# A change to a kernel

A Trainium2 kernel in raw Bass. Each change is traced through the code before it is run; then its result is given, and at the end why.

## The inputs

From the reference program:

~~~python
D_MODEL = 1024
BATCH = 1
SEQ = 256
DEPTH = 2
DEC_BATCH = 8
DEC_SEQ = 8
PAST_LEN = 2048
PAGE_SIZE = 128
N_EVEN = (DEPTH + 1) // 2
N_ODD = DEPTH // 2
NORM_EPS = 1e-6
MLA_HEADS = 8
MLA_NOPE = 64
MLA_ROPE = 32
MLA_V = 64
MLA_Q_RANK = 384
MLA_KV_RANK = 256
MLA_LAT = MLA_KV_RANK + MLA_ROPE
MLA_SCALE = (MLA_NOPE + MLA_ROPE) ** -0.5
ROPE_THETA = 10000.0
Q_BLOCK = 128
RWKV_HEADS = 8
RWKV_HEAD = 64
RWKV_DIM = RWKV_HEADS * RWKV_HEAD
RWKV_W_LORA = 64
RWKV_A_LORA = 64
RWKV_G_LORA = 128
RWKV_PROJ = 3 * RWKV_DIM + RWKV_W_LORA + RWKV_A_LORA + RWKV_G_LORA
RWKV_SPLITS = [RWKV_DIM, 2 * RWKV_DIM, 3 * RWKV_DIM, 3 * RWKV_DIM + RWKV_W_LORA, 3 * RWKV_DIM + RWKV_W_LORA + RWKV_A_LORA]
RWKV_LN_EPS = 64e-5
EVEN_IN = MLA_Q_RANK + MLA_LAT + RWKV_PROJ
EVEN_MIX = MLA_HEADS * MLA_V + RWKV_DIM
GLA_HEADS = 4
GLA_DK = 128
GLA_DV = 256
GLA_KDIM = GLA_HEADS * GLA_DK
GLA_VDIM = GLA_HEADS * GLA_DV
GLA_GATE_RANK = 16
GLA_GATE_NORM = 16.0
GLA_CHUNK = 64
D_FF = 2816
~~~

The reference program's inputs, by name, type and shape:

~~~text
x_prompt: float32 [1, 256, 1024]
x_sample: float32 [8, 8, 1024]
cache_mla: float32 [1, 160, 128, 288]
state_rwkv: float32 [1, 8, 8, 64, 64]
state_rwkv_shift: float32 [1, 8, 1792]
state_gla: float32 [1, 8, 4, 128, 256]
page_table: int32 [8, 16]
norm_mix_even: float32 [1, 1024]
norm_ffn_even: float32 [1, 1024]
w_in_even: float32 [1, 1024, 2464]
mla_q_norm: float32 [1, 384]
mla_kv_norm: float32 [1, 256]
mla_w_uq: float32 [1, 384, 768]
mla_w_uk: float32 [1, 256, 8, 64]
mla_w_uv: float32 [1, 256, 8, 64]
rwkv_mu: float32 [1, 1792]
rwkv_w0: float32 [1, 512]
rwkv_w2: float32 [1, 64, 512]
rwkv_a0: float32 [1, 512]
rwkv_a2: float32 [1, 64, 512]
rwkv_g2: float32 [1, 128, 512]
rwkv_k_k: float32 [1, 8, 64]
rwkv_k_a: float32 [1, 8, 64]
rwkv_r_k: float32 [1, 8, 64]
rwkv_ln_g: float32 [1, 8, 64]
rwkv_ln_b: float32 [1, 8, 64]
w_out_even: float32 [1, 1024, 1024]
ffn_w_gu_even: float32 [1, 1024, 5632]
ffn_w_down_even: float32 [1, 2816, 1024]
norm_mix_odd: float32 [1, 1024]
norm_ffn_odd: float32 [1, 1024]
w_in_odd: float32 [1, 1024, 3088]
gla_a2: float32 [1, 16, 512]
gla_ab: float32 [1, 512]
gla_norm: float32 [1, 4, 256]
w_out_odd: float32 [1, 1024, 1024]
moe_router: float32 [1, 1024, 8]
moe_w_gu: float32 [1, 8, 1024, 7168]
moe_w_down: float32 [1, 8, 3584, 1024]
final_norm: float32 [1024]
~~~

## The kernel

This version passes the check below. Parts that the changes do not touch are left out, as marked.

~~~python
from contextlib import ExitStack
import numpy as np
import concourse.bass as bass
from concourse import mybir
F32 = mybir.dt.float32
F32R = mybir.dt.float32r
I32 = mybir.dt.int32
ALU = mybir.AluOpType
ACT = mybir.ActivationFunctionType
AX_X = mybir.AxisListType.X
P = 128
D = 1024
DC = D // P
SEQ, NB, DS = 256, 8, 8
TOK = SEQ + NB * DS
TILES = [(0, P), (P, P), (2 * P, NB * DS)]
PAST, PAGE = 2048, 128
NPAGE = PAST // PAGE
H = 8
NOPE, ROPE, VD = 64, 32, 64
# ... lines 21 to 32 left out
DFF, DFE = 2816, 3584
# ... lines 34 to 49 left out
def constants():
# ... lines 51 to 54 left out
    f["ones"] = np.ones((P, P))
# ... lines 56 to 93 left out
    f["before"] = (i < j)
# ... lines 95 to 111 left out
def done(eng, ins, sig):
    ins.then_inc(sig.sem, 1)
# ... lines 114 to 116 left out
def model(nc, A, O):
# ... lines 118 to 129 left out
    def sbuf(scope, name, shape, dt=F32):
        names[0] += 1
        return scope.enter_context(nc.sbuf_tensor(f"{name}_{names[0]}", shape, dt))
    with ctx:
        CC, _ = constants()
        consts = sbuf(ctx, "consts", [P, sum(n for _, n in CC.values())])
        def C(name, rows=P, lo=0, hi=None):
            at, n = CC[name]
            return consts[0:rows, at + lo:at + (n if hi is None else hi)]
        vecs = sbuf(ctx, "vecs", [P, NVEC])
        def V(name, k=0, n=1):
            return vecs[:, VEC[name][0] + k:VEC[name][0] + k + n]
        xT = sbuf(ctx, "xT", [P, DC, TOK])
# ... lines 143 to 160 stand in the diff
            jobs = sbuf(mo, "jobs", [1, MAXJOB], I32)
# ... lines 162 to 168 stand in the diff
        for n in (3 * NE + 3, 192, 192, 3 * NE, 3 * NE, 3 * 8, NE, 24, 24, 24, 24, 8, 4):
            r_.append(hrow[:, at:at + n])
            at += n
        assert at <= 768
        r_l9, r_rank, r_mask, r_top = (r_[n].rearrange("p (i e) -> p i e", i=3) for n in (0, 3, 4, 5))
# ... lines 174 to 181 left out
        ps = [ctx.enter_context(nc.psum_tensor(f"bank{b}", [P, 512], F32)) for b in range(8)]
        dve_order, act_order, pool_order, stored = (Signal(ctx.enter_context(nc.semaphore(x))) for x in (
            "dve_order", "act_order", "pool_order", "stored"))
        def dv(v, ins):
            done(v, ins, dve_order)
        def ac(s, ins):
            done(s, ins, act_order)
        def po(g, ins):
            done(g, ins, pool_order)
        def store(eng, dst, src):
            eng.dma_start(dst, src).then_inc(stored.sem, 16)
            stored.n += 16
        def load(eng, dst, src, sig):
            eng.dma_start(dst, src).then_inc(sig.sem, 16)
            sig.n += 16
        class Linear:
            def __init__(self, name, tiles, banks):
                self.full, self.act, self.dve = sem(name + "_full"), sem(name + "_act"), sem(name + "_dve")
                self.tiles, self.banks = tiles, banks
                assert len(banks) % 2 == 0
# ... lines 202 to 223 left out
        def rms_steps(name, src, chunks, gain, dst, width, eps=EPS, bank=7, scratch=None):
            sq_ready, sum_ready, var_ready, rstd_ready = (sem(f"{name}_{x}") for x in ("sq", "sum", "var", "rstd"))
            def dve(v):
                dv(v, v.tensor_tensor(scratch[:, 0:chunks, :], src, src, ALU.mult))
# ... lines 228 to 232 left out
                for k in range(chunks):
                    last = v.scalar_tensor_tensor(out=dst[:, k, :], in0=src[:, k, :], scalar=gain[:, k:k + 1],
                                                  in1=rstd[:, :], op0=ALU.mult, op1=ALU.mult)
                dv(v, last)
            def pe(t):
                t.wait_ge(sq_ready, 1)
                for k in range(chunks):
                    mm = t.matmul(ps[bank][:, 0:TOK], C("ones"), scratch[:, k, :], start=(k == 0), stop=(k == chunks - 1))
# ... lines 241 to 249 left out
        def projection(name, w_dram, pieces, outs, src, norm=None):
            NS, NSP, NBK = 4, 3, 8
            with ExitStack() as st:
# ... lines 253 to 260 left out
                before = [sum(o[4] == outs[n][4] for o in outs[:n]) for n in range(len(outs))]
                def view(buf, slot, i):
                    n = pieces[i][1]
                    return buf[:, slot, 0:DC * n].rearrange("p (c n) -> p c n", c=DC)
# ... lines 265 to 272 left out
                with nc.Block() as block:
# ... lines 274 to 292 left out
                    def _(v):
                        if norm:
                            norm[0](v)
                        for i in range(len(pieces)):
                            if i < 2:
                                part = slice(DC // 2 * i, DC // 2 * (i + 1))
                                dv(v, v.tensor_copy(xhi[:, part, :], src[:, part, :]))
                                v.tensor_tensor(xlo[:, part, :], src[:, part, :], xhi[:, part, :].bitcast(F32), ALU.subtract).then_inc(x_split, 1)
# ... lines 301 to 305 left out
                    def _(t):
                        if norm:
                            norm[1](t)
                        for n, (piece, at, width, tile, _, _) in enumerate(outs):
                            if n == 0 or outs[n - 1][0] != piece:
                                t.wait_ge(split, piece + 1)
                            if n >= NBK:
                                t.wait_ge(taken[outs[n - NBK][4]], before[n - NBK] + 1)
# ... lines 314 to 325 left out
        with ExitStack() as ev:
# ... lines 327 to 330 left out
            with ExitStack() as ml:
# ... lines 332 to 341 left out
                with ExitStack() as st:
                    NS, NSP, NBK = 4, 3, 6
                    flat_h, flat_m = (x[:, :, :].rearrange("p c t -> p (c t)") for x in (hT, mixT))
                    xtok = [flat_h[:, 0:D], flat_h[:, D:2 * D], flat_m[:, 0:D]]
# ... lines 346 to 355 left out
                    ident_in, x_in = sem("ident_in"), [sem(f"x_in{i}") for i in range(3)]
# ... lines 357 to 366 left out
                    def piece_view(buf, slot, i):
                        n = pieces[i][1]
                        return buf[:, slot, 0:DC * n].rearrange("p (c n) -> p c n", c=DC)
                    with nc.Block() as block:
                        @block.sync
                        def _(sp):
                            w = A["w_in_even"][0].rearrange("(c p) n -> p c n", p=P)
                            def load_piece(i):
                                at, n = pieces[i]
                                if i >= NS:
                                    sp.wait_ge(split, i - NS + 1)
                                sp.dma_start(piece_view(ring, i % NS, i), w[:, :, at:at + n]).then_inc(landed[i % NS], 16)
                            sp.dma_start(consts[:, 0:257], A["consts"][:, 0:257]).then_inc(ident_in, 16)
                            for t in range(2):
                                sp.dma_start(xtok[t], A["x_prompt"][0, t * P:(t + 1) * P, :]).then_inc(x_in[t], 16)
                            sp.dma_start(xtok[2][0:64, :], A["x_sample"].rearrange("b t d -> (b t) d")).then_inc(x_in[2], 16)
                            for i in range(2):
                                load_piece(i)
                            load(sp, consts[:, 257:], A["consts"][:, 257:], consts_in)
                            for i in range(2, len(pieces)):
                                load_piece(i)
# ... lines 388 to 398 left out
                        def _(t):
                            t.wait_ge(ident_in, 16)
                            for g in range(6):
                                i, half = g // 2, g % 2
                                if half == 0:
                                    t.wait_ge(x_in[i], 16)
# ... lines 405 to 413 left out
                            for n, (piece, at, width, _) in enumerate(outs):
# ... lines 415 to 417 left out
                                if fresh and piece == SUM2_AT:
                                    t.wait_ge(sq2_ready, 1)
                                    for k in range(3):
                                        t.matmul(ps[6][:, 0:TOK], C("ones"), sq[:, k, :], start=(k == 0), stop=(k == 2))
                                    t.wait_ge(rt_ready, 1)
                                    for k in range(2):
                                        mm = t.matmul(ps[7][:, 0:TOK], C("ones"), sq[:, 3 + k, :], start=(k == 0), stop=(k == 1))
# ... lines 425 to 439 left out
                        def _(s):
# ... lines 441 to 466 left out
                            for i in range(1, len(pieces)):
                                split_hi(i)
                                if i == 1:
                                    s.wait_ge(sum_full, 1)
                                    s.activation(rstd[:, :], ps[7][:, 0:TOK], ACT.Sqrt, bias=C("eps"), scale=1.0 / D).then_inc(rt_ready, 1)
# ... lines 472 to 476 left out
                        def _(v):
# ... lines 478 to 494 left out
                            def take(piece):
                                for n, (p_, _, width, dst) in enumerate(outs):
                                    if p_ == piece:
                                        v.wait_ge(full, n + 1)
                                        ins = v.tensor_tensor(dst, ps[n % NBK][0:width, 0:TOK], rstd[0:width, :], ALU.mult)
                                        ins.then_inc(taken, 1)
# ... lines 501 to 566 left out
                with ExitStack() as qs:
                    qlT = sbuf(qs, "qlT", [P, 2, H, TOK])
                    qpT = sbuf(qs, "qpT", [P, 2, TOK])
                    with ExitStack() as st:
# ... lines 571 to 590 left out
                        with nc.Block() as block:
# ... lines 592 to 761 left out
                            def _(v):
# ... lines 763 to 781 left out
                                src = ps[7][0:2 * ROPE, :].rearrange("p (h b t) -> p b h t", h=H, b=NB)
                                v.tensor_copy(qsp[0:ROPE, 0:NB:2, :].rearrange("p b (h t) -> p b h t", h=H), src[0:ROPE, 0:NB:2])
                                v.tensor_copy(qodd.rearrange("p b (h t) -> p b h t", h=H), src[0:ROPE, 1:NB:2])
                                v.tensor_copy(qsp[ROPE:2 * ROPE, 1:NB:2, :].rearrange("p b (h t) -> p b h t", h=H), src[ROPE:2 * ROPE, 1:NB:2]).then_inc(q_turned, 1)
# ... lines 786 to 1007 left out
            with ExitStack() as rk:
# ... lines 1009 to 1018 left out
                with ExitStack() as st:
# ... lines 1020 to 1036 left out
                    with nc.Block() as block:
# ... lines 1038 to 1143 left out
                        def _(t):
# ... lines 1145 to 1175 left out
                            for n in range(9):
# ... lines 1177 to 1179 left out
                                src = (bF, kF, rwT)[n // 3]
# ... lines 1181 to 1192 left out
                with ExitStack() as st:
# ... lines 1194 to 1198 left out
                    with nc.Block() as block:
                        @block.tensor
                        def _(t):
                            n = xn = tn = dn = 0
                            for i, (lo, r) in enumerate(TILES):
# ... lines 1204 to 1220 left out
                                for li, s_ in enumerate(LEVELS[i]):
                                    lastlev = li == len(LEVELS[i]) - 1
                                    for g in range(2):
                                        t.wait_ge(x_ready, xn - 1 + g)
                                        if li:
                                            t.wait_ge(d_ready, dn - 1 + g)
# ... lines 1227 to 1241 left out
                        def _(v):
                            n = xn = tn = dn = 0
                            for i, (lo, r) in enumerate(TILES):
# ... lines 1245 to 1267 left out
                                for li, s_ in enumerate(LEVELS[i]):
# ... lines 1269 to 1275 left out
                                    for g in range(2):
                                        dn += 1
                                        v.wait_ge(d_full, dn)
# ... lines 1279 to 1284 left out
                with ExitStack() as st:
                    NCH = SEQ // RC
                    YB = (4, 7)
                    ST = sbuf(st, "ST", [P, NCH + 1, 4, RD])
# ... lines 1289 to 1295 left out
                    SN = S0T
# ... lines 1297 to 1305 left out
                    with nc.Block() as block:
                        @block.tensor
                        def _(t):
# ... lines 1309 to 1382 left out
                            for n in range(1 + NB):
                                if n >= 2:
                                    t.wait_ge(o_ready, n - 1)
                                for pr in range(4):
                                    src = ST[:, NCH, pr, :] if n == 0 else SN[:, n - 1, pr, :]
# ... lines 1388 to 1464 left out
        with ExitStack() as od:
            FC, GU, KG, HALF = DFF // P, DFF // 256, DC // 2, 2048
# ... lines 1467 to 1496 left out
            with ExitStack() as st:
# ... lines 1498 to 1502 left out
                dn = [(half, k, min(4, FC - k)) for half in range(2) for k in range(0, FC, 4)]
# ... lines 1504 to 1522 left out
                (hi_ready, split, full, used, dn_full, odd_act, odd_dve, x_added, x_hi, x_split, sq_ready, sum_full, root_ready,
                 m_hi, m_split, mean_full, ysq_ready, var_full, yroot_ready, yr_ready, yr_full, yr_taken, mix_ready,
                 gate_ready, gu_free, sil_ready, prod_ready, hhi_ready, hid_ready) = (sem(x) for x in (
# ... lines 1526 to 1549 left out
                with nc.Block() as block:
# ... lines 1551 to 1580 left out
                    def _(t):
# ... lines 1582 to 1609 left out
                        for i in range(GU0, DN0):
# ... lines 1611 to 1625 left out
                            mm.then_inc(used, 1)
                            if i == GU0:
                                t.wait_ge(sq_ready, 1)
                                t.matmul(ps[7][:, 0:TOK], C("ones"), sq[:, 0, :], start=True, stop=True).then_inc(sum_full, 1)
                        for i in range(DN0, ODD0):
                            half, k0, n = dn[i - DN0]
                            t.wait_ge(split, i + 1)
                            if half == 0:
                                t.wait_ge(gu_free, 2 * (GU - 1))
                                t.wait_ge(hid_ready, k0 + n)
# ... lines 1636 to 1643 left out
                            if k0 + n < FC:
                                mm.then_inc(used, 1)
                        for n, (piece, at, width, tile, _) in enumerate(outs):
# ... lines 1647 to 1690 left out
                            if n == 1:
                                t.wait_ge(sq_ready, 2)
                                t.matmul(ps[0][:, 0:TOK], C("ones"), sq[:, 0, :], start=True, stop=True).then_inc(sum_full, 1)
# ... lines 1694 to 1703 left out
                    def _(s):
# ... lines 1705 to 1709 left out
                        def x_part(k, gain, base):
                            s.wait_ge(x_added, base + k + 1)
# ... lines 1712 to 1727 left out
                        for i in range(3, PIECES):
# ... lines 1729 to 1737 left out
                            if i == 6:
                                s.wait_ge(sum_full, 1)
                                s.activation(rstd[:, :], ps[7][:, 0:TOK], ACT.Sqrt, bias=C("eps"), scale=1.0 / D).then_inc(root_ready, 1)
                            g = (i - 8) // 2
                            if i >= 8 and i % 2 == 0 and g < GU:
                                for j in range(2):
                                    s.wait_ge(gate_ready, 2 * g + j + 1)
                                    s.activation(hT[:, 4 + j, :], hT[:, j, :], ACT.Silu).then_inc(sil_ready, 1)
# ... lines 1746 to 1751 left out
                            if i == ODD0 + 2:
                                s.wait_ge(sum_full, 2)
                                s.activation(rstd[:, :], ps[0][:, 0:TOK], ACT.Sqrt, bias=C("eps"), scale=1.0 / D).then_inc(root_ready, 1)
                            if i == ODD0 + 4:
                                s.wait_ge(ab_ready, 1)
                                ac(s, s.activation(t2, t2, ACT.Exp, scale=-1.0))
                                ac(s, s.activation(t2, t2, ACT.Ln, bias=C("ones")[:, 0:1]))
# ... lines 1759 to 1770 left out
                        for k in range(0, DC, 2):
                            s.wait_ge(*taken(len(outs) - DC + k + 1))
                            ins = s.activation(gS[:, k:k + 2, :], gS[:, k:k + 2, :], ACT.Silu)
                            if k < 6:
                                ac(s, ins)
# ... lines 1776 to 1778 left out
                    def _(v):
# ... lines 1780 to 1783 left out
                        def x_add(m, bank, base):
                            v.tensor_tensor(xT[:, m, :], xT[:, m, :], ps[bank][:, 0:TOK], ALU.add).then_inc(x_added, 1)
                        def x_part(k, gain, base):
                            v.wait_ge(x_hi, base + k + 1)
# ... lines 1788 to 1832 left out
                        for i in range(3, PIECES):
# ... lines 1834 to 1845 left out
                            if gated:
                                b = 4 * (g % 2)
                                v.wait_ge(used, 2 * (g + 1))
# ... lines 1849 to 1872 left out
                            if gated:
                                v.wait_ge(gu_free, 2 * (g + 1))
                                for j in range(2):
                                    v.wait_ge(sil_ready, 2 * g + j + 1)
                                    v.tensor_tensor(hT[:, 6 + j, :], hT[:, 4 + j, :], hT[:, 2 + j, :], ALU.mult).then_inc(prod_ready, 1)
                                for j in range(2):
                                    n = 2 * g + j
                                    v.wait_ge(hhi_ready, n + 1)
                                    v.tensor_tensor(hlo[:, n, :], hT[:, 6 + j, :], hhi[:, n, :].bitcast(F32), ALU.subtract).then_inc(hid_ready, 1)
# ... lines 1882 to 1938 left out
            m_landed = [sem(f"moe_landed{n}") for n in range(NSM)]
            used, jobs_ready = sem("pieces_used"), sem("jobs_ready")
            (f_added, f_sq, f_acc, f_gained, f_sums, f_root, f_rms, f_rows, f_act, f_dve) = (
# ... lines 1942 to 1944 left out
            FORDER = [0, 2, 4, 6, 1, 3, 5, 7]
            flat_ring = m_ring[:, :, :].rearrange("p s n -> p (s n)")
            f_x, f_s = (flat_ring[:, n * DC * TOK:(n + 1) * DC * TOK].rearrange("p (c t) -> p c t", c=DC) for n in range(2))
            f_sum, f_tmp = (flat_ring[:, 2 * DC * TOK + n * TOK:2 * DC * TOK + (n + 1) * TOK] for n in range(2))
            f_r = f_tmp[:, 0:3]
# ... lines 1950 to 1975 stand in the diff
                NS, NSP = 4, 3
                ring2 = sbuf(st, "out_ring", [P, NS, DC * P])
                whi = sbuf(st, "out_w_hi", [P, NSP, DC * P], F32R)
                wlo = sbuf(st, "out_w_lo", [P, NSP, DC * P], F32R)
# ... lines 1980 to 2014 left out
                with nc.Block() as block:
                    @block.sync
                    def _(sp):
# ... lines 2018 to 2025 left out
                        for m in range(4):
                            sp.wait_ge(us_taken, 2 * m + 2)
                            for b in (m, 4 + m):
                                store(sp, O["new_gla_sample"][0, b].rearrange("h k v -> k h v"), Ss[:, b, :, :])
# ... lines 2030 to 2045 stand in the diff
                        rest = sp.value_load(njobs[0:1, 0:1], min_val=1, max_val=7)
                        with sp.Fori(0, rest) as j:
                            load_job(sp.value_load(jobs[0:1, bass.ds(j + STATIC, 1)], min_val=0, max_val=NE - 1), j, STATIC, 0)
                        for i, (lo, r) in enumerate(TILES):
# ... lines 2050 to 2055 left out
                    def _(t):
# ... lines 2057 to 2130 left out
                        for i, (lo, r) in enumerate(TILES):
                            mm = t.matmul(ps[LB[i]][0:r, NE:NE + 1], acc[:, lo:lo + r], C("ones")[:, 0:1], start=True, stop=True)
# ... lines 2133 to 2135 left out
                        def gather(s_, bank):
                            for i, (lo, r) in enumerate(TILES):
                                for y in range(4):
                                    mm = t.matmul(ps[bank][SL * y:SL * y + SL, 0:256], m_sel[0:r, i, SL * s_:SL * s_ + SL], row[0:r, i, 256 * y:256 * (y + 1)],
                                                  start=(i == 0), stop=(i == 2), tile_position=(0, SL * y))
# ... lines 2141 to 2149 left out
                        for i, (lo, r) in enumerate(TILES):
                            for k in range(i + 1):
                                rk_ = TILES[k][1]
                                lhs = C("before", r, 0, r) if k == i else C("ones", rk_, 0, r)
                                t.matmul(ps[1][0:r, i * NE:(i + 1) * NE], lhs, r_mask[0:rk_, k, :], start=(k == 0), stop=(k == i))
                        for k in range(3):
                            rk_ = TILES[k][1]
                            mm = t.matmul(ps[1][:, 3 * NE:4 * NE], C("ones", rk_), r_mask[0:rk_, k, :], start=(k == 0), stop=(k == 2))
# ... lines 2158 to 2160 left out
                        t.sem_inc(used, NSM)
# ... lines 2162 to 2164 left out
                        for s_ in range(SG):
                            gather(s_, 3 + s_)
                        SB, DB = [6, 7, 3, 4], [6, 7, 2]
                        def scatter(z, banks=SB):
                            for s_ in range(SG):
                                for y in range(4):
                                    part = slice(SL * y, SL * y + SL)
                                    mm = t.matmul(ps[banks[y]][:, 0:TOK], Y[part, s_, z * P:(z + 1) * P], selT[part, s_, :], start=(s_ == 0), stop=(s_ == SG - 1), tile_position=(SL * y, 0))
                            mm.then_inc(yo_full, 1)
                        def job(j, base):
                            def count(per, c):
                                return per * j + (per * base + c)
                            again = not (isinstance(j, int) and j == 0)
                            looped = not isinstance(j, int)
                            x_in = m_x[:, 1 if looped else j % 2]
                            def first(a, g, k, s_):
                                if a == 0 and g == 0 and k == 0:
                                    t.wait_ge(x_ready, count(SG, s_ + 1))
                                    if s_ == 0 and again:
                                        t.wait_ge(st_ready, count(SG, 0))
                                    if s_ == 2 and again:
                                        t.wait_ge(y_ready, count(SG, -2))
                            def products(act, banks, k, s_, slot, at, w, start, stop, before=None):
                                for g3 in range(SG):
                                    if before:
                                        before(g3)
                                    for y in range(4):
# ... lines 2192 to 2208 stand in the diff
                                        t.wait_ge(y_ready, count(SG, 0))
# ... lines 2210 to 2217 stand in the diff
                                        t.wait_ge(st_ready, count(SG, 1))
# ... lines 2219 to 2226 stand in the diff
                                        t.wait_ge(st_ready, count(SG, 2 + s_))
# ... lines 2228 to 2249 stand in the diff
                            job(j, 0)
                        t.wait_ge(jobs_ready, 1)
                        rest = t.value_load(njobs[0:1, 0:1], min_val=1, max_val=7)
                        with t.Fori(0, rest) as j:
                            job(j, STATIC)
                        t.wait_ge(y_ready, t.snap(SG * rest + SG * STATIC))
                        t.wait_ge(st_ready, t.snap(SG * rest + SG * STATIC))
                        t.wait_ge(x_ready, t.snap(SG * rest + SG * (STATIC + 1)))
                        for z in range(2):
                            scatter(z, FSB[z])
                        for n, c in enumerate((0, 2, 1, 3, 4, 6, 5, 7)):
                            t.wait_ge(f_gained, FORDER.index(c) + 1)
                            if n == 0:
                                t.wait_ge(f_added, 4)
                            if n == 4:
                                t.wait_ge(f_added, DC)
                            for i, (lo, r) in enumerate(TILES):
# ... lines 2267 to 2276 stand in the diff
                            if i >= NSP:
                                s.wait_ge(full, i - NSP + 1)
                            s.wait_ge(landed[i % NS], 16 * (i // NS + 1))
                            s.activation(whi[:, i % NSP, :], ring2[:, i % NS, :], ACT.Copy).then_inc(hi_ready, 1)
                        def mix_hi(n):
# ... lines 2282 to 2324 left out
                        s.activation(r_rms, r_l9[:, :, NE], ACT.Sqrt, bias=C("eps"), scale=1.0 / D).then_inc(rt_ready, 1)
# ... lines 2326 to 2331 left out
                        for i, (lo, r) in enumerate(TILES):
                            s.activation(gate[0:r, i, 0:NE], gate[0:r, i, 0:NE], ACT.Exp, scale=r_rms[0:r, i:i + 1])
                            ins = s.activation(r_top[0:r, i, 1:2], r_top[0:r, i, 1:2], ACT.Exp, scale=r_rms[0:r, i:i + 1])
                        ins.then_inc(ex_out, 1)
                        def silu_job(j, base):
                            def count(per, c):
                                return per * j + (per * base + c)
# ... lines 2339 to 2358 stand in the diff
                        for j in range(STATIC):
                            silu_job(j, 0)
                        s.wait_ge(jobs_ready, 1)
                        rest = s.value_load(njobs[0:1, 0:1], min_val=1, max_val=7)
                        with s.Fori(0, rest) as j:
                            silu_job(j, STATIC)
# ... lines 2365 to 2369 left out
                        s.wait_ge(f_sums, 1)
                        for i, (lo, r) in enumerate(TILES):
                            last = s.activation(f_r[0:r, i:i + 1], ps[5][0:r, i:i + 1], ACT.Sqrt, bias=C("eps", r), scale=1.0 / D)
# ... lines 2373 to 2378 left out
                    def _(v):
# ... lines 2380 to 2461 left out
                        def row_out(n):
                            v.wait_ge(rh_full, n + 1)
                            i, r = n // 2, TILES[n // 2][1]
                            v.tensor_scalar(row[0:r, i, 512:D], ps[RB[n]][0:r, :], r_rms[0:r, i:i + 1], None, ALU.mult).then_inc(rh_dve, 1)
# ... lines 2466 to 2477 left out
                        for s_ in range(SG):
# ... lines 2479 to 2482 left out
                        dv(v, v.tensor_tensor_scan(r_order, C("ones", P, 0, 24), r_over, 0.0, ALU.mult, ALU.add))
                        dv(v, v.tensor_scalar(njobs[0:1, 0:1], r_order[0:1, 23:24], float(NE - STATIC), None, ALU.add))
# ... lines 2485 to 2514 left out
                            last.then_inc(yo_added, 1)
                        def hidden_job(j, base):
                            def count(per, c):
                                return per * j + (per * base + c)
# ... lines 2519 to 2533 stand in the diff
                                    y_add(z, count(2, z - 1))
                            for k, (lo, r) in enumerate(TILES):
                                last = v.tensor_scalar(selg[0:r, k, :, :].rearrange("p s (y t) -> p s y t", t=SL),
                                                       C("slots", r).rearrange("p (s o t) -> p s o t", o=1, t=SL).to_broadcast([r, SG, 4, SL]),
                                                       slotno[0:r, k, column(j, base)], gate[0:r, k, column(j, base)], ALU.is_equal, ALU.mult)
                            last.then_inc(selg_ready, 1)
# ... lines 2540 to 2554 stand in the diff
                        for j in range(STATIC):
                            hidden_job(j, 0)
                        rest = v.value_load(njobs[0:1, 0:1], min_val=1, max_val=7)
                        with v.Fori(0, rest) as j:
                            hidden_job(j, STATIC)
                        for n, c in enumerate(FORDER):
                            if n % 4 == 0:
                                v.wait_ge(yo_full, v.snap(2 * rest + (2 * STATIC - 1 + n // 4)))
                            v.tensor_tensor(xT[:, c, :], xT[:, c, :], ps[FSB[n // 4][n % 4]][:, 0:TOK], ALU.add).then_inc(f_added, 1)
                            if n == 2:
                                v.wait_ge(f_sq, 2)
                                dv(v, v.tensor_tensor(f_sum, f_s[:, FORDER[0], :], f_s[:, FORDER[1], :], ALU.add))
                            if n > 2:
                                v.wait_ge(f_sq, n)
                                dv(v, v.tensor_tensor(f_sum, f_sum, f_s[:, FORDER[n - 1], :], ALU.add))
                        v.wait_ge(f_sq, DC)
                        v.tensor_tensor(f_sum, f_sum, f_s[:, FORDER[DC - 1], :], ALU.add).then_inc(f_acc, 1)
# ... lines 2572 to 2576 left out
                        for i, (lo, r) in enumerate(TILES):
                            v.tensor_scalar(row[0:r, i, 512:D], ps[FRB[1][i]][0:r, :], f_r[0:r, i:i + 1], None, ALU.mult).then_inc(f_dve, 1)
        mixers.close()
_OUTS = [("y_prompt", (1, SEQ, D)), ("y_sample", (NB, DS, D)), ("new_mla_prompt", (1, 1, SEQ, LAT)), ("new_mla_sample", (1, NB, DS, LAT)),
# ... lines 2581 to 2596 left out
~~~

## The check

Each version is built for the chip and then run in the instruction-level simulator with its race detector on. The run must end, and the outputs must be finite and agree with the reference within bounds. A version can fail by a data race, a semaphore race, a deadlock, NaN or inf, wrong values, a read of memory that it has not written, or a refusal by the build. The simulator fills memory that was never written with NaN and refuses most reads of bytes that still belong to an earlier tile. The race detector takes semaphore waits and drains, with what follows from them, as order. Queue order serves between TensorE's matmuls and transposes, except in the row-tile case below; on another engine it does not order a compute instruction's write after an earlier compute instruction's read, whatever the distance. It also counts as data races, when nothing orders them, two engines on one PSUM bank and 32-partition quadrant, reads included; two matmuls from different row tiles of one tiling mode into one bank and quadrant; and two Pool instructions in which different Q7 cores both read or both write the same 16 partitions, the cores being counted from each operand's start partition. A wait on an engine's compute instruction covers its earlier compute instructions. Most reads of SBUF or PSUM bytes last written under another tensor's name are refused, padding included.

## Change 1, to the kernel above

~~~diff
--- before.py
+++ after.py
@@ -143,18 +143,18 @@
         rstd = sbuf(ctx, "rstd", [P, TOK])
         M_SLOT, NSM, M_EARLY = 2048, 14, 3
         CAP, SG, SL = 96, 3, 32
-        GW, NG, GP = 1024, 4, 8
+        WIDE = [2048, 1536]
         FT = DFE // P
-        FIRST_DN = 28
+        FIRST_DN = 4 * DC
         M_PIECES = FIRST_DN + FT // 2
         STATIC = NE - 1
-        assert M_PIECES % NSM == 0
+        USES = [len(range(n, M_PIECES, NSM)) for n in range(NSM)]
+        assert STATIC * M_PIECES % NSM == 0
         with ExitStack() as mo:
             row = sbuf(mo, "rowH", [P, 3, D])
-            sil = sbuf(mo, "sil", [P, SG, 256])
+            sil = sbuf(mo, "sil", [P, SG, 512])
             selg = sbuf(mo, "selg", [P, 3, SG, P])
-            selT = sbuf(mo, "selT", [P, SG, TOK])
-            gap = sbuf(mo, "gap", [P, 3072 - SG * 256 - 9 * P - SG * TOK])
+            gap = sbuf(mo, "gap", [P, 3072 - SG * 512 - 9 * P])
             m_ring = sbuf(mo, "ring", [P, NSM, M_SLOT])
             slotno = sbuf(mo, "slotno", [P, 3, MAXJOB])
             gate = sbuf(mo, "gate", [P, 3, MAXJOB])
@@ -162,7 +162,8 @@
             njobs = sbuf(mo, "njobs", [1, 8], I32)
             m_sel = sbuf(mo, "sel", [P, 3, CAP])
             m_x = sbuf(mo, "x", [P, 2, SG, DC, SL])
-            hrow = sbuf(mo, "hrow", [P, 768])
+            hrow = sbuf(mo, "hrow", [P, SG * 512])
+            selT = sbuf(mo, "selT", [P, SG, TOK])
             m_h = sbuf(mo, "hid", [P, SG, FT, SL])
             Y = sbuf(mo, "Y", [P, SG, 256])
         at, r_ = 0, []
@@ -1950,26 +1951,23 @@
             (sel_ready, selg_ready, xg_full, x_ready, st_full, st_ready, sil_ready, h_ready, hid_ready, y_ready, yo_full, yo_added) = (
                 sem(f"moe_{x}") for x in ("sel_ready", "selg_ready", "gathered", "x_ready", "sel_turned", "selT_ready", "silu_ready",
                                           "hidden_ready", "hid_ready", "y_ready", "scattered", "y_added"))
-            def load_piece(sp, gu, dn, i):
-                s_ = i % NSM
+            def load_piece(sp, gu, dn, i, s_):
                 if i < FIRST_DN:
-                    g, a, k0, nk, w = piece_of(i)
-                    src = gu[:, k0:k0 + nk, a, g * GW:g * GW + w]
+                    g, a, k = piece_of(i)
+                    sp.dma_start(m_ring[:, s_, 0:WIDE[g]], gu[:, k, a, WIDE[0] * g:WIDE[0] * g + WIDE[g]]).then_inc(m_landed[s_], 16)
                 else:
-                    g, b, nk = (i - FIRST_DN) // 4, 2 * ((i - FIRST_DN) % 4), 2
-                    src = dn[g * GW:g * GW + 4 * quarter(g), :].rearrange("(p b) n -> p b n", p=P)[:, b:b + 2, :]
-                sp.dma_start(m_ring[:, s_, :].rearrange("p (c n) -> p c n", c=nk), src).then_inc(m_landed[s_], 16)
+                    g, b = (0, 2 * (i - FIRST_DN)) if i < FIRST_DN + DC else (1, 2 * (i - FIRST_DN - DC))
+                    src = dn[WIDE[0] * g:WIDE[0] * g + WIDE[g], :].rearrange("(p b) n -> p b n", p=P)[:, b:b + 2, :]
+                    sp.dma_start(m_ring[:, s_, :].rearrange("p (c n) -> p c n", c=2), src).then_inc(m_landed[s_], 16)
             def expert_weights(e):
                 if isinstance(e, int):
                     return A["moe_w_gu"][0, e].rearrange("(p c) (a n) -> p c a n", p=P, a=2), A["moe_w_down"][0, e]
                 return (A["moe_w_gu"][0, bass.ds(e, 1)].rearrange("e (p c) (a n) -> p (e c) a n", p=P, a=2),
                         A["moe_w_down"][0, bass.ds(e, 1)].rearrange("e f n -> (e f) n"))
             def piece_of(i):
-                if i < 24:
-                    return i // GP, i % GP // 4, 2 * (i % 4), 2, GW
-                return 3, (i - 24) // 2, 4 * (i % 2), 4, DFE - 3 * GW
+                return i // (2 * DC), i // DC % 2, i % DC
             def quarter(g):
-                return GW // 4 if g < 3 else (DFE - 3 * GW) // 4
+                return WIDE[g] // 4
             def column(j, base):
                 return slice(j + base, j + base + 1) if isinstance(j, int) else bass.ds(j + base, 1)
             with ExitStack() as st:
@@ -2030,16 +2028,17 @@
                         sp.wait_ge(mix_ready, 6)
                         gu, dn = expert_weights(0)
                         for i in range(M_EARLY):
-                            load_piece(sp, gu, dn, i)
+                            load_piece(sp, gu, dn, i, i)
                         sp.wait_ge(stored.sem, stored_all)
                         sp.wait_ge(rh_full, 6)
                         for i in range(M_EARLY, NSM):
-                            load_piece(sp, gu, dn, i)
+                            load_piece(sp, gu, dn, i, i)
                         def load_job(e, j, base, first_piece):
                             gu, dn = expert_weights(e)
                             for i in range(first_piece, M_PIECES):
-                                sp.wait_ge(used, M_PIECES * j + (M_PIECES * base + i + 1))
-                                load_piece(sp, gu, dn, i)
+                                later = M_PIECES - NSM if not isinstance(j, int) and i < M_PIECES % NSM else 0
+                                sp.wait_ge(used, M_PIECES * j + (M_PIECES * base + i + 1 + (NSM - M_PIECES % NSM if later else 0)))
+                                load_piece(sp, gu, dn, i, i % NSM if not isinstance(j, int) else (M_PIECES * j + i) % NSM)
                         for j in range(STATIC):
                             load_job(j, j, 0, NSM if j == 0 else 0)
                         sp.wait_ge(jobs_ready, 1)
@@ -2192,17 +2191,20 @@
                                         mm = t.matmul(ps[banks[g3]][SL * y:SL * y + SL, 0:w], act[:, g3, k, :], m_ring[:, slot, at + y * w:at + (y + 1) * w],
                                                       start=start, stop=stop, tile_position=(0, SL * y))
                                 return mm
+                            def landed_piece(i):
+                                t.wait_ge(m_landed[i % NSM], 16 * (USES[i % NSM] * j + STATIC * M_PIECES // NSM + i // NSM + 1) if looped
+                                          else 16 * ((M_PIECES * j + i) // NSM + 1))
+                            def slot(i):
+                                return i % NSM if looped else (M_PIECES * j + i) % NSM
                             for i in range(FIRST_DN):
-                                g, a, k0, nk, w = piece_of(i)
-                                t.wait_ge(m_landed[i % NSM], count(48, 16 * (i // NSM + 1)))
-                                if g >= 1 and k0 == 0:
-                                    t.wait_ge(sil_ready if a == 0 else h_ready, count(NG, g))
-                                if i == 4 and again:
+                                g, a, k = piece_of(i)
+                                landed_piece(i)
+                                if g == 1 and k == 0:
+                                    t.wait_ge(sil_ready if a == 0 else h_ready, count(2, 1))
+                                if i == 3 and again:
                                     t.wait_ge(yo_added, count(2, 0))
-                                for q in range(nk):
-                                    k = k0 + q
-                                    mm = products(x_in, [3 * a, 3 * a + 1, 3 * a + 2], k, 0, i % NSM, q * w, quarter(g), k == 0, k == DC - 1,
-                                                  before=(lambda s_: first(a, g, k, s_)))
+                                mm = products(x_in, [3 * a, 3 * a + 1, 3 * a + 2], k, 0, slot(i), 0, quarter(g), k == 0, k == DC - 1,
+                                              before=(lambda s_: first(a, g, k, s_)))
                                 mm.then_inc(used, 1)
                                 if i < 2 and again:
                                     if i == 0:
@@ -2210,8 +2212,8 @@
                                     else:
                                         t.wait_ge(yo_added, count(2, -1))
                                     scatter(i)
-                                if i in (8, 10, 12):
-                                    s_ = (8, 10, 12).index(i)
+                                if i in (5, 7, 9):
+                                    s_ = (5, 7, 9).index(i)
                                     if s_ == 0:
                                         t.wait_ge(selg_ready, count(1, 1))
                                     if s_ == 2:
@@ -2219,8 +2221,8 @@
                                     for n, (lo, r) in enumerate(TILES):
                                         mm = t.transpose(ps[6 + s_ % 2][:, lo:lo + r], selg[0:r, n, s_, :], C("ident", r, 0, r))
                                     mm.then_inc(st_full, 1)
-                                if i in (14, 17, 20) and not looped:
-                                    s_ = (14, 17, 20).index(i)
+                                if i in (12, 17, 22) and not looped:
+                                    s_ = (12, 17, 22).index(i)
                                     if s_ == 0:
                                         t.wait_ge(sel_ready, count(1, 2))
                                     if s_ < 2:
@@ -2228,22 +2230,22 @@
                                     else:
                                         t.wait_ge(x_ready, count(SG, SG + 1))
                                     gather(s_, 7 - s_ % 2)
-                            t.wait_ge(sil_ready, count(NG, NG))
+                            t.wait_ge(sil_ready, count(2, 2))
                             if looped:
                                 t.wait_ge(st_ready, count(SG, SG))
                             else:
                                 t.wait_ge(x_ready, count(SG, 2 * SG))
                             for d in range(FT // 2):
                                 i = FIRST_DN + d
-                                t.wait_ge(m_landed[i % NSM], count(48, 16 * (i // NSM + 1)))
-                                if 2 * d % GP == 0:
-                                    t.wait_ge(hid_ready, count(NG, 2 * d // GP + 1))
+                                landed_piece(i)
+                                if d in (0, DC):
+                                    t.wait_ge(hid_ready, count(2, d // DC + 1))
                                 for q in range(2):
-                                    mm = products(m_h, DB, 2 * d + q, 0, i % NSM, q * D, D // 4, d == 0 and q == 0, d == FT // 2 - 1 and q == 1)
+                                    mm = products(m_h, DB, 2 * d + q, 0, slot(i), q * D, D // 4, d == 0 and q == 0, d == FT // 2 - 1 and q == 1)
                                 mm.then_inc(used, 1)
                                 if d in (7, 8, 9) and looped:
                                     if d == 7:
-                                        t.wait_ge(h_ready, count(NG, NG))
+                                        t.wait_ge(h_ready, count(2, 2))
                                         t.wait_ge(sel_ready, count(1, 2))
                                     gather(d - 7, d - 4)
                         for j in range(STATIC):
@@ -2267,10 +2269,11 @@
                                 mm = t.transpose(ps[FRB[c // 4][i]][0:r, c % 4 * P:(c % 4 + 1) * P], f_x[:, c, lo:lo + r], C("ident"))
                             if n % 4 == 3:
                                 mm.then_inc(f_rows, 1)
-                        t.wait_ge(f_acc, 1)
-                        for i, (lo, r) in enumerate(TILES):
-                            mm = t.matmul(ps[5][0:r, i:i + 1], f_sum[:, lo:lo + r], C("ones")[:, 0:1], start=True, stop=True)
-                        mm.then_inc(f_sums, 1)
+                            if n == 6:
+                                t.wait_ge(f_acc, 1)
+                                for i, (lo, r) in enumerate(TILES):
+                                    mm = t.matmul(ps[5][0:r, i:i + 1], f_sum[:, lo:lo + r], C("ones")[:, 0:1], start=True, stop=True)
+                                mm.then_inc(f_sums, 1)
                     @block.scalar
                     def _(s):
                         def split_hi(i):
@@ -2339,20 +2342,18 @@
                             def silu(g, last_piece):
                                 s.wait_ge(used, count(M_PIECES, NSM + last_piece + 1))
                                 if g or not (isinstance(j, int) and j == 0):
-                                    s.wait_ge(h_ready, count(NG, g))
+                                    s.wait_ge(h_ready, count(2, g))
                                 for s_ in range(SG):
                                     ins = s.activation(sil[:, s_, 0:quarter(g)], ps[s_][:, 0:quarter(g)], ACT.Silu)
                                 ins.then_inc(sil_ready, 1)
                             def sel_out(s_):
                                 s.wait_ge(st_full, count(SG, s_ + 1))
                                 s.activation(selT[:, s_, :], ps[6 + s_ % 2][:, 0:TOK], ACT.Copy).then_inc(st_ready, 1)
-                            silu(0, 3)
                             sel_out(0)
+                            silu(0, 7)
                             sel_out(1)
-                            silu(1, 11)
                             sel_out(2)
-                            silu(2, 19)
-                            silu(3, 25)
+                            silu(1, 23)
                             s.wait_ge(used, count(M_PIECES, NSM + M_PIECES))
                             for bank, s_ in ((2, 2), (6, 0), (7, 1)):
                                 s.activation(Y[:, s_, :], ps[bank][:, 0:256], ACT.Copy).then_inc(y_ready, 1)
@@ -2519,15 +2520,15 @@
                             def hidden(g, last_piece):
                                 n = quarter(g)
                                 v.wait_ge(used, count(M_PIECES, NSM + last_piece + 1))
-                                v.wait_ge(sil_ready, count(NG, g + 1))
+                                v.wait_ge(sil_ready, count(2, g + 1))
                                 if g or not (isinstance(j, int) and j == 0):
-                                    v.wait_ge(hid_ready, count(NG, g))
+                                    v.wait_ge(hid_ready, count(2, g))
                                 for s_ in range(SG):
-                                    ins = v.tensor_tensor(hrow[:, 256 * s_:256 * s_ + n], sil[:, s_, 0:n], ps[3 + s_][:, 0:n], ALU.mult)
+                                    ins = v.tensor_tensor(hrow[:, 512 * s_:512 * s_ + n], sil[:, s_, 0:n], ps[3 + s_][:, 0:n], ALU.mult)
                                 ins.then_inc(h_ready, 1)
-                                v.wait_ge(h_ready, count(NG, g + 1))
+                                v.wait_ge(h_ready, count(2, g + 1))
                                 for s_ in range(SG):
-                                    ins = v.transpose(m_h[:, s_, GP * g:GP * g + n // SL, :], hrow[:, 256 * s_:256 * s_ + n].rearrange("p (r b) -> p b r", r=SL))
+                                    ins = v.transpose(m_h[:, s_, 16 * g:16 * g + n // SL, :], hrow[:, 512 * s_:512 * s_ + n].rearrange("p (r b) -> p b r", r=SL))
                                 ins.then_inc(hid_ready, 1)
                             if not (isinstance(j, int) and j == 0):
                                 for z in range(2):
@@ -2540,15 +2541,13 @@
                             for k, (lo, r) in enumerate(TILES):
                                 last = v.tensor_scalar(m_sel[0:r, k, :], C("slots", r), slotno[0:r, k, column(j, base + 1)], 1.0, ALU.is_equal, ALU.mult)
                             last.then_inc(sel_ready, 1)
-                            hidden(0, 7)
                             if isinstance(j, int):
                                 x_turn((j + 1) % 2, 0, 7, count(SG, SG + 1))
-                            hidden(1, 15)
+                            hidden(0, 15)
                             if isinstance(j, int):
                                 x_turn((j + 1) % 2, 1, 6, count(SG, SG + 2))
                                 x_turn((j + 1) % 2, 2, 7, count(SG, SG + 3))
-                            hidden(2, 23)
-                            hidden(3, 27)
+                            hidden(1, 31)
                             if not isinstance(j, int):
                                 for s_ in range(SG):
                                     x_turn(1, s_, 3 + s_, count(SG, SG + s_ + 1))
~~~

### Trace

1. The diff, in order.
- Sizes: `WIDE = [2048, 1536]`, `FIRST_DN` is 32, `M_PIECES` is 46, `USES` is new. `sil` and `hrow` grow to 1536 columns, `selT` moves behind `hrow`, and `gap` is resized.
- `load_piece` takes a slot. Gate/up pieces become one k-chunk of 2048 or 1536 columns, and the down pieces are regrouped.
- `load_job` gets new `used` thresholds and slots.
- TensorE `job`: `m_landed` counts, slots, widths in banks 0-5, and new positions for transposes and gathers.
- The `f_acc`/`f_sums` block moves to n == 6.
- ScalarE: two `silu` calls, with `sel_out(0)` first.
- VectorE: two `hidden` calls with 512-column rows.

2. Constants. `r_l9` has a column `NE` and carries the name 9, so NE = 8 and STATIC = 7. FT = 28 and M_PIECES = 32 + 14 = 46. 7*46 = 322 = 23*14, so the assert holds. 46 = 3*14 + 4, so USES is 4 for slots 0-3 and 3 for slots 4-13.

3. Layout. Before: sil 768, selg 1152, selT 960, gap 192, sum 3072. After: 1536 + 1152 + 384 = 3072. Ring, `slotno`, `m_sel`, `m_x` and the start of `hrow` keep their addresses, so early ring loads and `r_` views (`at <= 768`) land as before. Later tensors move up. `mo` closes before the next allocations, so its tensors overlay later scopes. The main sum is 3072+3072+28672+288+1536+1536+960+2688+768 = 42592 words, about 170 KB, plus xT and rstd at 11.5 KB. The widths of `consts` and `vecs` are left out, so the total cannot be formed; growth is 6912 bytes.

4. Do the moved buffers hit live bytes of an earlier scope? `selT`, `m_h`, the new half of `hrow` and `Y` are first written behind piece products or transposes of job 0, after all earlier TensorE work. `selg` moves 768 words up and is written by VectorE at the start of job 0. The last readers of that stretch are in left-out lines, and no printed line shows a conflict.

5. Static ring. Slot is (46j+i)%14, and the loader waits `used >= 46j+i+1`. `used` starts at 14, so global piece G waits for G-14, the same slot's last user. Job 0 piece 14 waits 15, so piece 0 is done. Job 1 piece 0 is G = 46, slot 4, and waits for piece 32, slot 4. `m_landed` needs 16*(G//14+1) = 64, slot 4's fourth load. The last piece, G = 321, has slot 13 and count 23.

6. Looped ring. Slot is i%14. Is slot 0 free when the next looped job loads piece 0? Its last user is piece 42 of the job before, global G-4, which needs 14 + (G-4) + 1 = G+11. The code waits G+1+(14-4) = G+11. Piece 3 follows piece 45 by the same sum. For i = 4, the last user is piece 32, G-18, covered by the G-14 wait. From i = 14 the distance is 14. On the first looped trip the old user is G-14, also covered. Landed: slot 0 waits 16*(4j+23+i//14+1); for j = 1, i = 0 this is 28 loads: 23 + 4 + 1. Slot 4, j = 1: 23+3+1 = 27. The counts match. No load needs a TensorE piece after itself, so no cycle. Only one load per slot is in flight, so the Trainium skill's warning in "DMA: Bandwidth & Descriptors" about two DMAs sharing a semaphore does not apply.

7. Shapes. Gate/up source `gu[:, k, a, 0:2048]` or `2048:3584` matches the destination widths. TensorE reads 4*512 = 2048 or 4*384 = 1536 columns, all freshly loaded. An output of 512 fp32 fills exactly one bank, as the Trainium skill's "PSUM" page allows. Down pieces 32-39 take b = 0..14 of 16; 40-45 take b = 0..10 of 12.

8. Does the hidden transpose match the down rows? Column r*16+b on block y goes to partition 32y+r, chunk b: feature 512y+16r+b = 16p+b, as in `(p b)`. For g = 1 it is 12p+b, chunks 16..27. `m_h` has 28. The d = 8 wait covers chunk 16. The values agree.

9. Piece order: 0-7 gate, 8-15 up, 16-23 gate, 24-31 up. `silu` uses 7 and 23, `hidden` uses 15 and 31. At i = 16 `sil_ready` frees banks 0-2; at i = 24 `h_ready` frees banks 3-5. `sil` waits for `h_ready`, `hrow` for `hid_ready`. The next job's `m_h` write waits for 16 of its own pieces, past the former down products.

10. Banks in a repeated job. Scatters after i = 0, 1 use 6, 7, 3, 4. `yo_added` for both is waited at i = 3, before the bank 6 transpose at i = 5 and up products at i = 8. Bank 2 at i = 0 waits for the first Y copy through `y_ready` at count(SG,-2). Bank 5's last reader, the second `hidden`, is covered by the `hid_ready` wait at d = 8; looped gathers into 3-5 are covered by `x_ready`.

11. Transposes at 5, 7, 9: the third reuses bank 6 after `st_ready` 1. Gathers at 12, 17, 22 into 7, 6, 7 wait `st_ready` 2, 3 and `x_ready` SG+1. The looped gathers at d = 7-9 wait `h_ready` count(2,2), freeing banks 3-5.

12. Can ScalarE block with `sel_out(0)` ahead of `silu(0,7)`? `st_full` 1 comes after i = 5, which needs only `selg_ready`; VectorE gives that after both `y_add`, fed by the scatters at i = 0, 1. TensorE at 9 needs only `sel_out(0)`; at 12 it needs `sel_out(1)`, behind eight pieces and `st_full` 2. At 16, 17 the inputs exist. At 22 it needs the first x_turn, placed before `hidden(0,15)`. At 24 it needs `hidden(0)`. No cycle. `selT` is overwritten only after the i = 5 transpose, which follows both scatters.

13. Tail. At n = 6 all adds were waited at n = 4, so bank 5 has been read. `f_acc` needs `f_sq` 8; the ScalarE squares are left out, but the printed f_acc chain needs no `f_rows`. Bank 5 was already used after the first transposes. The n = 7 transpose still carries the second `f_rows`.

14. Weighing: the riskiest new access is the looped reload of slots 0-3, whose previous users are pieces 42-45; the `NSM - M_PIECES % NSM` term closes it. The remaining doubt is overlay and space in left-out lines. The forecast is a pass.

Verdict before the run: it passes the check (chance of passing: 82 in 100).

### Result

The version failed with a data race.

~~~text
RaceCondition: Single-core race (core 0)
READ(ring_9) without proper synchronization with prior op WRITE(ring_9) that updates moe_landed4_305 to 64, but this READ only waited on moe_landed4_305 >= 48 since its last clear or decrement (2 increments before that are not counted). The prior op is SDMA packets on HWDGE queue of SP (qSPDynamicHW) engines 0,1,2,3,4,5,6,7,8,9,10,11,12,13,14,15 (#323 on engine 0).
Prior Instruction I-10220 :  SP DMACopy wait:S[pieces_used_315]>=47 out=[dt.float32@ring_9_set+8192:[[28672, 128], [1, 2048]]] in=[dt.float32@in_moe_w_gu_set+7340032:[[57344, 128], [1, 2048]]] queue=qSPDynamicHW mode=Copy oob_is_err=True cce_op=AluOpType.bypass single_packet=False ant_dge_precooked=True  update:S[moe_landed4_305]+=16
Current Instruction I-12502 :  PE Matmult wait:S[moe_selT_ready_332]>=3 out=[dt.float32@bank0_set:[[512, 32], [1, 512]]] in=[dt.float32@ring_9_set+8192:[[28672, 128], [1, 512]], dt.float32@x_15_set+768:[[1536, 128], [1, 32]]] start_tensor_calc=True stop_tensor_calc=False tile_size=(128, 32) tile_position=(0, 0) 
~~~

## Trying a fix

The DMA is I-10220. Its `pieces_used` >= 47, ring offset 8192 and expert-1 source identify job 1, piece 0: global piece 46, slot 4, fourth load, raising `moe_landed4` to 64. The reader, I-12502, is that piece's first matmul into bank0, with `x` from the second half of `m_x`. Its newest wait on `moe_landed4` is 48, made for job 0, piece 32. `landed_piece(0)` does compute 16*(46//14+1) = 64, but the change's `m_landed[i % NSM]` puts that wait on `m_landed[0]`, while `slot(0)` reads slot 4 and the loader signals `m_landed[4]`. Every static job whose 46*j is no multiple of 14 has the slip. A repair must make semaphore and slot agree. The loader and matmuls already agree, so only the wait's index needs mending; the looped form stays `i % NSM`.

~~~diff
--- before.py
+++ after.py
@@ -2193,5 +2193,5 @@
                                 return mm
                             def landed_piece(i):
-                                t.wait_ge(m_landed[i % NSM], 16 * (USES[i % NSM] * j + STATIC * M_PIECES // NSM + i // NSM + 1) if looped
+                                t.wait_ge(m_landed[slot(i)], 16 * (USES[i % NSM] * j + STATIC * M_PIECES // NSM + i // NSM + 1) if looped
                                           else 16 * ((M_PIECES * j + i) // NSM + 1))
                             def slot(i):
~~~

Job 1, piece 0 now waits for `m_landed[4]` >= 64, exactly the load in the message; both product loops use the helper. Reuse of a slot follows the `used` increment of its last reader, so no uncounted load can race with the wait. Static jobs leave 23 loads per slot, which the looped counts continue. `slot` is defined before the first call. No space changes. The remaining risk is a second fault in the moved buffers, left-out lines or tail. Chance of passing: 82 in 100.

The patched version passed the check.

The pass confirms that waiting on the semaphore of the slot read closes the race in the static jobs, and that the moved buffers, looped counts and tail hide no second fault that this check finds; the patched version was not run on a chip. It cures the fault and keeps the whole change. Each wait now names its own piece's load, so no order beyond need is added, and no printed line shows another place to mend.

## Why change 1 failed

The deciding rule is in the Trainium skill's "DMA: Bandwidth & Descriptors": once a DMA's full count has arrived on its completion semaphore, its data has landed. The wait that was made, on `m_landed[0]`, was already met by job 0's piece 42. Before the change, `assert M_PIECES % NSM == 0` with 42 pieces made `i % NSM` the slot in every job, so semaphore and slot agreed.

A chip is exposed too: nothing holds the matmul until the data lands, so stale or partial weights are possible. The thirteen pieces between slot 4's release and its next read may often hide this (not run).

The trace in hindsight. Step 5 went wrong. It wrote "`m_landed` needs 16*(G//14+1) = 64, slot 4's fourth load", checking the threshold and assuming that the semaphore's index was the slot. The trace had just computed slot 4, while the printed wait takes `i % NSM`, with i = 0 in that very trip.

Since 46 % 14 = 4, the offsets for jobs 0 to 6 are 0, 4, 8, 12, 2, 6, 10: only job 0 is right. The last static piece, i = 45, has slot 13 and count 23 as stated, but its wait was on `m_landed[3]`.

Step 6's looped counts stand, because there both indices are `i % NSM`; the patched version keeps them and passes. Its sentence "Only one load per slot is in flight" did not hold for the static jobs: the load of global piece 60 into slot 4 waits only until piece 46 has been used, and nothing held piece 46 until its own load had landed. Step 14 ranked the looped reload as riskiest and left the static wait's index unexamined.

To carry over. When a change makes a ring slot depend on the job because the piece count no longer divides by the ring size, compare the index of the buffer, of the DMA's increment and of the reader's wait in a second job, as well as the threshold.
